# A change to a kernel

A Trainium2 kernel in Tile. Each change is traced through the code before it is run; then its result is given, and at the end why.

## The inputs

From the reference program:

~~~python
D_MODEL = 1024
BATCH = 1
SEQ = 1024
DEPTH = 2
HEAD_DIM = 64
DSW_GROUPS = ((128, 1), (512, 4), (2048, 16))
DSW_HEADS_PER_GROUP = 4
DSW_HEADS = DSW_HEADS_PER_GROUP * len(DSW_GROUPS)
SB_HEADS = D_MODEL // (4 * HEAD_DIM)
W_A = DSW_HEADS * HEAD_DIM
W_B = SB_HEADS * HEAD_DIM
OUT_A = DSW_HEADS_PER_GROUP * HEAD_DIM
OUT_B = W_B
N_IN = 3 * W_A + 3 * W_B + 2 * D_MODEL
BLOCK = 128
D_FF = 2816
CONV_WIDTH = 3
RMS_EPS = 1e-6
kernel_name = "hybrid_dilated_stickbreaking_gated_block"
_drawn_inputs = setup_inputs
def setup_inputs(seed: int = 0) -> dict:
    key = jax.random.key(seed)
    ks = jax.random.split(key, 12)
    f32 = jnp.float32
    x = jax.random.normal(ks[0], (BATCH, SEQ, D_MODEL), f32)
    norm1 = 1.0 + 0.05 * jax.random.normal(ks[1], (DEPTH, D_MODEL), f32)
    w_in = jax.random.normal(ks[2], (DEPTH, D_MODEL, N_IN), f32) * D_MODEL ** -0.5
    b_gate = 0.01 * jax.random.normal(ks[3], (DEPTH, 2 * D_MODEL), f32)
    w_br = jax.random.normal(ks[4], (DEPTH, OUT_A + OUT_B, D_MODEL), f32) * OUT_A ** -0.5
    w_o = jax.random.normal(ks[5], (DEPTH, D_MODEL, D_MODEL), f32) * D_MODEL ** -0.5
    norm2 = 1.0 + 0.05 * jax.random.normal(ks[6], (DEPTH, D_MODEL), f32)
    w_up = jax.random.normal(ks[7], (DEPTH, D_MODEL, 2 * D_FF), f32) * D_MODEL ** -0.5
    conv_w = jax.random.normal(ks[8], (DEPTH, CONV_WIDTH, D_FF), f32) * CONV_WIDTH ** -0.5
    conv_b = 0.01 * jax.random.normal(ks[9], (DEPTH, D_FF), f32)
    w_down = jax.random.normal(ks[10], (DEPTH, D_FF, D_MODEL), f32) * D_FF ** -0.5
    norm_f = 1.0 + 0.05 * jax.random.normal(ks[11], (D_MODEL,), f32)
    return {"x": x, "norm1": norm1, "w_in": w_in, "b_gate": b_gate, "w_br": w_br, "w_o": w_o,
            "norm2": norm2, "w_up": w_up, "conv_w": conv_w, "conv_b": conv_b, "w_down": w_down,
            "norm_f": norm_f}
def setup_inputs(seed=0):
    import zlib
    import numpy as np
    out = dict(_drawn_inputs(seed))
    spreads = {}
    factors = {'b_gate': 25.687, 'conv_b': 7.577}
    for name, (base, spread) in spreads.items():
        noise = np.random.default_rng([zlib.crc32(name.encode()), seed]).standard_normal(out[name].shape)
        drawn = base * np.exp(spread * noise) if base else spread * noise
        out[name] = __import__('jax').numpy.asarray(drawn.astype(out[name].dtype))
    for name, factor in factors.items():
        out[name] = (out[name] * factor).astype(out[name].dtype)
    return out
~~~

## The kernel

This version passes the check below. Parts that the changes do not touch are left out, as marked.

~~~python
import concourse.bass as bass
import concourse.tile as tile
from concourse import mybir
from concourse._compat import with_exitstack
from concourse.masks import make_identity
F32 = mybir.dt.float32
F32R = mybir.dt.float32r
I32 = mybir.dt.int32
BF16 = mybir.dt.bfloat16
AF = mybir.ActivationFunctionType
ALU = mybir.AluOpType
PSUM = bass.MemoryType.PSUM
DRAM = bass.MemoryType.DRAM
P = 128
T = 1024
D = 1024
KD = D // P
HF = 512
DFF = 2816
NF = DFF // P
W_A = 768
OFF_QA, OFF_KA, OFF_VA = 0, W_A, 2 * W_A
OFF_QB, OFF_KB, OFF_VB = 2304, 2560, 2816
OFF_G = 3072
SCALE = 0.125
FAR = 1e30
SLOPES = [2.0 ** (-8.0 * h / 12) for h in range(1, 13)]
EPS = 1e-6
# ... lines 29 to 34 stand in the diff
    return ap.bitcast(F32)
@with_exitstack
def trunk_kernel(ctx, tc, x, norm1, w_in, b_gate, w_br, w_o, norm2, w_up, conv_w, conv_b, w_down, norm_f, out, depth=None, probe=None):
    nc = tc.nc
    act, dve, pe, pool = nc.scalar, nc.vector, nc.tensor, nc.gpsimd
    depth = depth or norm1.shape[0]
    xin, yout = x[0], out[0]
    cp = ctx.enter_context(tc.tile_pool(name="cp", bufs=1))
    sb = ctx.enter_context(tc.tile_pool(name="sb", bufs=1))
    ps = ctx.enter_context(tc.tile_pool(name="ps", bufs=2, space=PSUM))
    dr = ctx.enter_context(tc.tile_pool(name="dr", bufs=1, space=DRAM))
    ident = cp.tile([P, P], F32, name="ident")
    make_identity(nc, ident)
# ... lines 48 to 56 left out
    def masks():
        t = [sb.tile([P, 256], F32, tag="pt", bufs=PT, name=f"msk{i}") for i in range(3)]
        pool.memset(t[0][:, 0:P], 0.0)
        pool.affine_select(t[0][:, 0:P], t[0][:, 0:P], [[-1, P]], ALU.is_gt, -FAR, base=0, channel_multiplier=1)
        dve.tensor_copy(mask_b, t[0][:, 0:P])
        pool.iota(t[1], [[-1, 256]], base=P, channel_multiplier=1, allow_small_or_imprecise_dtypes=True)
        pool.affine_select(t[1], t[1], [[-1, 256]], ALU.is_ge, FAR, base=P, channel_multiplier=1)
        pool.affine_select(t[2], t[1], [[1, 256]], ALU.is_ge, FAR, base=0, channel_multiplier=-1)
        dve.tensor_copy(base0, t[2])
        rem = sb.tile([P, 256], I32, tag="pt", bufs=PT, name="rem")
        pool.iota(rem, [[-1, 256]], base=256, channel_multiplier=1)
        dve.tensor_scalar(rem, rem, 3, None, ALU.bitwise_and)
        dve.tensor_copy(t[0], rem)
        dve.tensor_scalar(t[0], t[0], FAR, None, ALU.mult)
        dve.tensor_tensor(base2, t[1], t[0], ALU.add)
    g1 = cp.tile([P, 1, KD], F32, name="g1")
    g2 = cp.tile([P, 1, KD], F32, name="g2")
    bg = cp.tile([P, 1, 16], F32, name="bg")
    cw = cp.tile([P, 3, NF], F32, name="cw")
# ... lines 76 to 90 stand in the diff
    df = [dr.tile([4, T], F32, name=f"df{i}") for i in range(2)]
    def bank(tag, name):
        return ps.tile([P, 512], F32, tag=tag, name=name)
    def small(name, dtype=F32):
        return sb.tile([P, 512], dtype, tag="pt", bufs=PT, name=name)
    def big(name, dtype=F32):
        return sb.tile([P, 2, T], dtype, tag="e8", bufs=6, name=name)
    def split(hi, lo, src):
        act.copy(hi, src)
        dve.tensor_tensor(lo, src, f32(hi), ALU.subtract)
    def weights(src, cols):
        per = 512 // cols
        got = []
        src = src.rearrange("(k p) n -> p k n", p=P)
        for r in range(0, KD, per):
            raw = sb.tile([P, per, cols], F32, tag="wr", bufs=NRAW, name="w_raw")
            nc.sync.dma_start(raw, src[:, r : r + per, :])
            hi = sb.tile([P, per, cols], F32R, tag="wh", bufs=4, name="w_hi")
            lo = sb.tile([P, per, cols], F32R, tag="wl", bufs=4, name="w_lo")
            split(hi, lo, raw)
            got += [(hi[:, i, :], lo[:, i, :]) for i in range(per)]
        return got
    def product(o, pairs, first=True, last=True):
        n = len(pairs)
        quantum = 2 * 512 // o.shape[-1]
        for i, ((lh, ll), (rh, rl)) in enumerate(pairs):
            pe.matmul(o, lh, rh, start=(first and i == 0), stop=False)
            pe.matmul(o, lh, rl, start=False, stop=False)
            pe.matmul(o, ll, rh, start=False, stop=(last and i == n - 1))
            if i % quantum == quantum - 1 and i < n - 1:
                yield
    def drive(side, main, ratio, lead=0):
        due = 0.0
        for _ in range(lead):
            next(main, 0)
        for _ in side:
            due += ratio
            while due >= 1.0:
                due -= 1.0
                if next(main, 0) == 0:
# ... lines 131 to 153 stand in the diff
                self.now = None
        def advance(self, rate):
            self.due += rate
            while self.due >= 1.0:
                self.due -= 1.0
                if not self.step():
                    self.due = 0.0
        def until(self, names):
            while not set(names) <= self.done:
                assert self.step(), (names, self.done)
        def finish(self):
# ... lines 165 to 170 stand in the diff
                sc, micro = make()
                for f in sc:
                    f()
                    dense.advance(rate)
                dense.done.add(name + "s")
            dense.until(rest)
# ... lines 177 to 187 stand in the diff
                if pending and set(pending[1]) <= dense.done:
# ... lines 189 to 194 stand in the diff
                if nxt and j >= at:
                    nxt.pop(0)()
                    at += gap
                    if not nxt:
                        dense.done.add(items[i + 1][0] + "s")
# ... lines 200 to 206 stand in the diff
            if nxt:
                for f in nxt:
                    f()
                    dense.advance(rate)
                dense.done.add(items[i + 1][0] + "s")
            micro = nmicro
    H = [[None, None], [None, None]]
    def h_part(n, k):
        return H[n][0][:, k, :], H[n][1][:, k, :]
    def new_h(n):
        H[n] = [
            sb.tile([P, KD, HF], F32R, tag=f"hh{n}", name=f"hh{n}"),
            sb.tile([P, KD, HF], F32R, tag=f"hl{n}", name=f"hl{n}"),
        ]
    X = [None, None]
    def new_x(n):
        X[n] = sb.tile([P, KD, HF], F32, tag=f"x{n}", name=f"x{n}")
    ACC = [None, None]
    def norm_add(n, e):
        if e == 0:
            ACC[n] = sb.tile([P, 2, HF], F32, tag="ql", bufs=2, name="nrm")
        acc, sq = ACC[n][:, 0, :], ACC[n][:, 1, :]
        act.activation(sq if e else acc, X[n][:, e, :], AF.Square)
        if e:
            pool.tensor_tensor(acc, acc, sq, ALU.add)
    def norm(n, gain):
        acc = ACC[n][:, 0, :]
        ss = sb.tile([P, 8], F32, tag="ss", bufs=2, name="ss")
        tot = bank("t", "nrm_t")
        for c in range(4):
            pe.matmul(tot[:, c : c + 1], acc[:, c * P : (c + 1) * P], ones, start=True, stop=True, skip_group_check=True)
        yield
        act.activation(ss[:, 0:4], tot[:, 0:4], AF.Sqrt, bias=eps[:, 0:1], scale=1.0 / D)
        dve.reciprocal(ss[:, 4:8], ss[:, 0:4])
        rb = bank("t", "nrm_b")
        for c in range(4):
            pe.matmul(rb[:, c * P : (c + 1) * P], ss[:, 4 + c : 5 + c].to_broadcast([P, P]), ident, start=True, stop=True, skip_group_check=True)
        yield
        new_h(n)
        for e in range(KD):
            hf = small("hf")
            dve.scalar_tensor_tensor(hf, X[n][:, e, :], gain[:, e : e + 1], rb, ALU.mult, ALU.mult)
            hi, lo = H[n][0][:, e, :], H[n][1][:, e, :]
            act.copy(hi, hf)
            (pool if e % 2 else dve).tensor_tensor(lo, hf, f32(hi), ALU.subtract)
            if e < KD - 1:
# ... lines 253 to 260 stand in the diff
                t = 2 * m + j
                n, c = t // 4, t % 4
                tok = slice(c, HF, 4) if tiled else slice(c * P, (c + 1) * P)
                pairs = []
                for k in range(KD):
                    hh, hl = h_part(n, k)
                    pairs.append(((hh[:, tok], hl[:, tok]), w[k]))
                yield from product(o[:, j * 256 : (j + 1) * 256], pairs)
                if j == 0:
                    yield
            ov = o.rearrange("p (j h c) -> p j h c", j=2, h=4)
            vv = vt[:, 2 * m : 2 * m + 2, :, :]
            act.copy(vv[:, :, :, 0:64], ov)
            dve.tensor_tensor(vv[:, :, :, 64:128], ov, f32(vv[:, :, :, 0:64]), ALU.subtract)
            yield
    def view(t, tiled, n):
        if tiled:
            return t.rearrange("p (r n j) -> p n r j", r=4, n=2)[:, n, :, :]
        return t[:, n * HF : (n + 1) * HF]
    def grid(o, tiled):
        return o.rearrange("p (j r) -> p r j", r=4) if tiled else o
    def keys_half(kt, w, n, tiled):
        o = bank("ps", "k_ps")
        yield from product(o, [(w[k], h_part(n, k)) for k in range(KD)])
        og = grid(o, tiled)
        ka, kb = view(kt[:, 0, :], tiled, n), view(kt[:, 1, :], tiled, n)
        act.copy(ka[0:64], og[0:64])
        act.copy(kb[64:128], og[64:128])
        dve.tensor_tensor(ka[64:128], og[0:64], f32(ka[0:64]), ALU.subtract)
        dve.tensor_tensor(kb[0:64], og[64:128], f32(kb[64:128]), ALU.subtract)
        yield
    def queries_half(q, w, n, tiled, scale):
        qt, ql = q
        o = bank("ps", "q_ps")
        yield from product(o, [(w[k], h_part(n, k)) for k in range(KD)])
        og = grid(o, tiled)
        qa, qb, qv = (view(a, tiled, n) for a in (qt[:, 0, :], qt[:, 1, :], ql))
        for q2, src in ((qa, og[0:64]), (qb, og[64:128])):
            act.mul(q2[0:64], src, scale)
            act.mul(q2[64:128], src, scale)
        dve.scalar_tensor_tensor(qv[0:64], og[0:64], scale, f32(qa[0:64]), ALU.mult, ALU.subtract)
# ... lines 302 to 321 stand in the diff
    def scores(o, s, q, k, qs, ks):
        qt, ql = q
        r = slice(64 * s, 64 * s + 64)
        pe.matmul(o, qt[:, s, qs], k[:, s, ks], start=True, stop=False, skip_group_check=True)
        pe.matmul(o, ql[r, qs], k[r, s, ks], start=False, stop=True, skip_group_check=True)
    def parts(src, n, name):
        hi, lo = small(name + "h", F32R), small(name + "l", F32R)
        with tc.high_priority(offset=AHEAD):
            split(hi[:, :n], lo[:, :n], src[:, :n])
        return hi, lo
    def fold(dst, o):
        n = o.shape[-1]
        tmp = small("fold")
        with tc.high_priority(offset=AHEAD):
            act.copy(tmp[0:64, :n], o[64:128, :])
            dve.tensor_tensor(dst, o[0:64, :], tmp[0:64, :n], ALU.add)
    def stick_item(pr, s, qp):
        if "ob" not in R:
            R["ob"] = big("ob")
        q, k, vt, ob = R["qb", pr], R["kb", pr], R["vb"], R["ob"]
        hd = 2 * pr + s
        rows, st, shared = {}, {}, {}
        def score(a):
            i = 2 * qp + a
            L = P * (i + 1)
            bt = rows[a] = sb.tile([P, T], F32, tag="p4", bufs=4, name="beta")
# ... lines 348 to 363 left out
        def turn(kb):
            tp = bank("t", "sb_t")
            todo = blocks(kb)
# ... lines 367 to 389 left out
    def near_item(pr, s):
        if s == 0:
            R["st0", pr] = sb.tile([P, 2, 2, 8], F32, tag="st0", bufs=2, name="st0")
        if "on" not in R:
            R["on"] = big("on")
        q, k, vt, on, st = R["q0", pr], R["k0", pr], R["v0"], R["on"], R["st0", pr]
        slot = 2 * pr + s
        got, shared = {}, {}
        def score(m):
# ... lines 399 to 402 left out
                got[m // 2] = sb.tile([P, T], F32, tag="p4", bufs=4, name="p0")
            z = bank("s", "z0")
            todo = []
# ... lines 406 to 416 left out
        def turn(i, some):
            tp = bank("t", "t0")
# ... lines 419 to 425 left out
        def apply(i, some, n, first, last):
# ... lines 427 to 442 left out
            if last:
                fold(on[64 * s : 64 * s + 64, pr, n * HF : (n + 1) * HF], o)
                if s == 1 and n == 1:
                    tp = bank("t", "st0_t")
                    pe.transpose(tp[0:32, 0:P], st.rearrange("p a s b -> p (a s b)"), ident)
                    row = sb.tile([32, P], F32, tag="pt", bufs=PT, name="st0_r")
                    act.copy(row, tp[0:32, 0:P])
                    nc.sync.dma_start(dn[pr].rearrange("c (b p) -> (c b) p", p=P), row)
        micro = []
# ... lines 452 to 467 left out
    def far_item(pr, s, r, share):
        slot = 2 * pr + s
        qk = [(R["q1", pr], R["k1", pr]), (R["q2", pr], R["k2", pr])]
        if s == 0 and r == 0:
            R["st1", pr] = sb.tile([P, 2, 2, 2, 4], F32, tag="st1", bufs=2, name="st1")
            R["ot", pr] = None
        st = R["st1", pr]
        shared = {}
        def score():
# ... lines 477 to 481 left out
            pt = shared["p"] = sb.tile([P, T], F32, tag="p4", bufs=4, name="p1")
# ... lines 483 to 487 left out
            for n in range(2):
                flat = pt[:, 256:768] if n else pt[:, 0:256]
# ... lines 490 to 496 left out
        def turn(g):
            pt = shared["p"]
            tp = bank("t", "t1")
# ... lines 500 to 503 left out
        def apply(g):
# ... lines 505 to 511 left out
            if r % 2 == 1 and g == 1:
                if R["ot", pr] is None:
                    R["ot", pr] = sb.tile([P, T], F32, tag="ot", name="ot")
# ... lines 515 to 518 left out
    def join(pr):
        st, on, ot = R["st1", pr], R["on"], R["ot", pr]
# ... lines 521 to 529 left out
        dve.tensor_tensor(w[:, 3, :], w[:, 1, :], nat[:, 1, :], ALU.mult)
        dve.tensor_tensor(w[:, 4, :], w[:, 2, :], far_[:, 1, :], ALU.mult)
        dve.tensor_tensor(w[:, 3, :], w[:, 3, :], w[:, 4, :], ALU.add)
        dve.reciprocal(w[:, 5, :], w[:, 3, :])
        dve.tensor_tensor(f[:, 0, :], w[:, 1, :], w[:, 5, :], ALU.mult)
        dve.tensor_tensor(f[:, 1, :], w[:, 2, :], w[:, 5, :], ALU.mult)
        nc.sync.dma_start(tok_view(df[pr]), f.rearrange("j a (s n r) -> j (a s) n r", s=2, n=2))
        fn = sb.tile([P, T], F32, tag="p4", bufs=4, name="fn")
        ft = sb.tile([P, T], F32, tag="p4", bufs=4, name="ft")
        for a, t in enumerate((fn, ft)):
            for s in range(2):
                nc.sync.dma_start(t[64 * s : 64 * s + 64, :], df[pr][2 * a + s, :].partition_broadcast(64))
        dve.tensor_tensor(on[:, pr, :], on[:, pr, :], fn, ALU.mult)
        for n in range(2):
            src = ot.rearrange("p (r n j) -> p n j r", r=4, n=2)[:, n]
            fv = ft.rearrange("p (n j r) -> p n j r", n=2, r=4)[:, n]
            dve.tensor_tensor(fv, src, fv, ALU.mult)
        dve.tensor_tensor(on[:, pr, :], on[:, pr, :], ft, ALU.add)
    def gate(l, c):
# ... lines 549 to 554 stand in the diff
            t = small("gt")
            act.activation(t, o, AF.Identity, bias=bg[:, 0, cc : cc + 1])
            nc.sync.dma_start(gs[e, n, :, ab, :], t)
# ... lines 558 to 605 stand in the diff
            for i in range(8):
                needs = ["b1"] if pr else []
                items.append((f"B{pr}{i}", needs, [], RATE[0], lambda pr=pr, i=i: stick_item(pr, i // 4, i % 4)))
        for pr in range(2):
            for s in range(2):
                items.append((f"N{pr}{s}", [f"0{pr}"], ["v0"], RATE[1], lambda pr=pr, s=s: near_item(pr, s)))
        for pr in range(2):
            share = {}
            for i in range(8):
                if i % 4 == 0:
                    share = {}
                items.append((f"T{pr}{i}", [f"1{pr}", f"2{pr}"], ["v1", "v2"], RATE[2 + pr], lambda pr=pr, i=i, share=share: far_item(pr, i // 4, i % 4, share)))
        attend(dense, items)
        dense.finish()
# ... lines 620 to 628 stand in the diff
            hi, lo = big("oh_" + nm, F32R), big("ol_" + nm, F32R)
            for n in range(2):
                for c in range(2):
                    sl = slice(n * HF, (n + 1) * HF)
                    split(hi[:, c, sl], lo[:, c, sl], src[:, c, sl])
            oh[nm] = (hi, lo)
        todo = [(n, e) for n in range(2) for e in range(KD)]
        gts, wbs, late = {}, [], []
        def gate_in(i):
            if i < len(todo):
                n, e = todo[i]
                gt = gts[i] = sb.tile([P, 2, HF], F32, tag="p4", bufs=4, name="gin")
                nc.sync.dma_start(gt, gs[e, n])
# ... lines 642 to 658 stand in the diff
        for i, (n, e) in enumerate(todo):
            sl = slice(n * HF, (n + 1) * HF)
            if e == 0:
                new_h(n)
            if e % 2 == 0:
                wb = wbs.pop(0)
                branch_in(i + 2)
# ... lines 666 to 672 stand in the diff
                dve.tensor_tensor(gt[:, ab, :], gt[:, ab, :], o, ALU.mult)
            m = small("mrg")
            pool.tensor_tensor(m, gt[:, 0, :], gt[:, 1, :], ALU.add)
            late.append((n, e, m))
# ... lines 677 to 688 stand in the diff
        def conv(j, n, o, halo):
            tap = [cw[:, i, j : j + 1] for i in range(3)]
            c = small("cv")
            act.activation(c, o, AF.Identity, bias=cb[:, 0, j : j + 1], scale=tap[2])
            dve.scalar_tensor_tensor(c[:, 1:], o[:, 0 : HF - 1], tap[1], c[:, 1:], ALU.mult, ALU.add)
            dve.scalar_tensor_tensor(c[:, 2:], o[:, 0 : HF - 2], tap[0], c[:, 2:], ALU.mult, ALU.add)
            if n == 0:
                dve.tensor_copy(halo, o[:, HF - 2 : HF])
            else:
                dve.scalar_tensor_tensor(c[:, 0:1], halo[:, 1:2], tap[1], c[:, 0:1], ALU.mult, ALU.add)
# ... lines 699 to 720 stand in the diff
                lo = sb.tile([P, D], F32R, tag="p4", bufs=4, name="wd_lo")
            else:
                both = big("wd", F32R)
                hi, lo = both[:, 0, :], both[:, 1, :]
            for c in (slice(0, 512), slice(512, 1024)):
                raw = sb.tile([P, 512], F32, tag="wr", bufs=NRAW, name="wd_raw")
                nc.sync.dma_start(raw, w_down[l][j * P : (j + 1) * P, c])
                split(hi[:, c], lo[:, c], raw)
            W[j] = (hi, lo)
        def down(js, n, e, sub=slice(0, HF)):
            ec = slice(e * P, (e + 1) * P)
            sl = slice(n * HF + sub.start, n * HF + sub.stop)
            o = bank("t" if e % 2 else "o", "d_ps")[:, : sub.stop - sub.start]
            for _ in product(o, [((W[j][0][:, ec], W[j][1][:, ec]), (G[j][:, 0, sl], G[j][:, 1, sl])) for j in js]):
                pass
            dve.tensor_tensor(X[n][:, e, sub], X[n][:, e, sub], o, ALU.add)
        sizes = [GRP] * ((NF - 4) // GRP) + [4]
        groups, at = [], 0
# ... lines 739 to 756 stand in the diff
            for e in range(KD):
                down(js, 0, e)
                norm_add(0, e)
            nc.sync.dma_start(xs[0], X[0])
            def second():
                for e in range(KD):
                    down(js, 1, e)
                    norm_add(1, e)
                    yield
            drive(norm(0, g1[:, 0, :]), second(), 0.7, 2)
            nc.sync.dma_start(xs[1], X[1])
            return norm(1, g1[:, 0, :])
        return go
    def leave(down, js):
        gf = sb.tile([P, D], F32, tag="ot", name="gf")
        nc.sync.dma_start(gf, norm_f.partition_broadcast(P))
        def quarter(u):
            for e in range(KD):
                down(js, u // 2, e, slice(256 * (u % 2), 256 * (u % 2) + 256))
                yield
        def store(u):
            for c in range(2):
                n, t0 = u // 2, 256 * (u % 2) + c * P
                ss = sb.tile([P, 8], F32, tag="ss", bufs=2, name="ss")
                y = sb.tile([P, 2, HF], F32, tag="ql", bufs=2, name="y")
                tps = []
                for d2 in range(2):
                    tp = bank("s" if c else "ps", "y_t")
                    for d in range(4):
                        pe.transpose(tp[:, d * P : (d + 1) * P], X[n][:, 4 * d2 + d, t0 : t0 + P], ident)
                    act.activation(y[:, d2, :], tp, AF.Square, accum_out=ss[:, d2 : d2 + 1])
                    tps.append(tp)
                    yield
                dve.tensor_tensor(ss[:, 2:3], ss[:, 0:1], ss[:, 1:2], ALU.add)
                act.activation(ss[:, 3:4], ss[:, 2:3], AF.Sqrt, bias=eps[:, 0:1], scale=1.0 / D)
                dve.reciprocal(ss[:, 4:5], ss[:, 3:4])
                for d2 in range(2):
                    dve.scalar_tensor_tensor(y[:, d2, :], tps[d2], ss[:, 4:5], gf[:, d2 * HF : (d2 + 1) * HF], ALU.mult, ALU.mult)
                nc.sync.dma_start(yout[n * HF + t0 : n * HF + t0 + P, :], y.rearrange("p a b -> p (a b)"))
        for _ in quarter(0):
            pass
        for u in range(1, 4):
            g = quarter(u)
            next(g)
            next(g)
            drive(store(u - 1), g, 1.0)
        for _ in store(3):
            pass
    def first():
# ... lines 806 to 811 stand in the diff
                t0 = n * HF + c * P
                xr = sb.tile([P, T], F32, tag="p4", bufs=4, name="xr")
                nc.sync.dma_start(xr, xin[t0 : t0 + P, :])
                if n == 0 and c == 0:
                    nc.sync.dma_start(gb, norm1[0].partition_broadcast(P))
                sq = sb.tile([P, T], F32, tag="ql", bufs=2, name="xsq")
                ss = sb.tile([P, 8], F32, tag="ss", bufs=2, name="ss")
# ... lines 819 to 826 stand in the diff
                    tv = tp.rearrange("p (e t) -> p e t", e=4)
                    hi, lo = (h[:, e0 : e0 + 4, c * P : (c + 1) * P] for h in H[n])
# ... lines 829 to 842 stand in the diff
        for l in range(depth):
            pending = mixer(l, pending)
            pending = ffn(l, pending, enter(l + 1) if l + 1 < depth else leave)
_INS = ["x", "norm1", "w_in", "b_gate", "w_br", "w_o", "norm2", "w_up", "conv_w", "conv_b", "w_down", "norm_f"]
def kernel(**inputs):
    import numpy as np
    import concourse.bacc as bacc
    from concourse.bass_utils import run_bass_kernel_spmd
    nc = bacc.Bacc("TRN2", target_bir_lowering=False, num_devices=1)
    arrays, args = {}, []
    for name in _INS:
        a = np.ascontiguousarray(inputs[name])
        arrays[f"in_{name}_dram"] = a
        args.append(nc.dram_tensor(f"in_{name}_dram", a.shape, mybir.dt.from_np(a.dtype), kind="ExternalInput").ap())
    args.append(nc.dram_tensor("out_0_dram", (1, T, D), F32, kind="ExternalOutput").ap())
# ... lines 858 to 861 left out
~~~

## The check

Each version is built for the chip and then run in the instruction-level simulator with its race detector on. The run must end, and the outputs must be finite and agree with the reference within bounds. A version can fail by a data race, a semaphore race, a deadlock, NaN or inf, wrong values, a read of memory that it has not written, or a refusal by the build. The simulator fills memory that was never written with NaN and refuses most reads of bytes that still belong to an earlier tile. Tile gives a tile its slot at its first write; tiles of one tag take their slots in the order in which the code first writes them, while other ready work may be reordered; a deadlock over slots is found when the kernel is built.

## Change 1, to the kernel above

~~~diff
--- before.py
+++ after.py
@@ -29,6 +29,7 @@
 GRP = 2
 NRAW = 2
 PT = 5
+WARM = 12
 RATE = (0.7, 0.85, 1.0, 1.2)
 AHEAD = 200
 def f32(ap):
@@ -76,15 +77,12 @@
     cb = cp.tile([P, 1, NF], F32, name="cb")
     def columns(dst, src):
         rows = src.shape[0] * (src.shape[1] // P)
-        flat = src.rearrange("a (c p) -> (a c) p", p=P)
-        d2 = dst.rearrange("p a c -> p (a c)")
-        for r0 in range(0, rows, P):
-            n = min(P, rows - r0)
-            raw = sb.tile([P, P], F32, tag="pt", bufs=PT, name="raw_c")
-            nc.sync.dma_start(raw[:n, :], flat[r0 : r0 + n, :])
-            pt = ps.tile([P, 512], F32, tag="t", name="pt_c")
-            pe.transpose(pt[:, :n], raw[:n, :], ident[:n, :n])
-            dve.tensor_copy(d2[:, r0 : r0 + n], pt[:, :n])
+        raw = sb.tile([P, P], F32, tag="pt", bufs=PT, name="raw_c")
+        nc.sync.dma_start(raw[:rows, :], src.rearrange("a (c p) -> (a c) p", p=P))
+        yield
+        pt = ps.tile([P, 512], F32, tag="t", name="pt_c")
+        pe.transpose(pt[:, :rows], raw[:rows, :], ident[:rows, :rows])
+        dve.tensor_copy(dst.rearrange("p a c -> p (a c)"), pt[:, :rows])
     xs = [dr.tile([P, KD, HF], F32, name=f"xs{n}") for n in range(2)]
     gs = dr.tile([KD, 2, P, 2, HF], F32, name="gs")
     dn = [dr.tile([4, T], F32, name=f"dn{i}") for i in range(2)]
@@ -131,23 +129,35 @@
                     due = -1e9
         for _ in main:
             pass
-    def chain(*gens):
-        for g in gens:
-            yield from g
+    def relay(*units):
+        units = list(units)
+        if units:
+            next(units[0])
+        for i, u in enumerate(units):
+            if i + 1 < len(units):
+                next(units[i + 1])
+            yield from u
     class Dense:
         def __init__(self):
-            self.main, self.fill, self.done, self.now = [], [], set(), None
+            self.main, self.fill, self.done = [], [], set()
+            self.now = self.nxt = None
             self.due = 0.0
+        def choose(self):
+            if self.main and self.main[0][1] <= self.done:
+                name, _, gen = self.main.pop(0)
+            elif self.fill:
+                name, gen = None, self.fill.pop(0)
+            else:
+                return None
+            next(gen)
+            return name, gen
         def step(self):
             while True:
                 if self.now is None:
-                    if self.main and self.main[0][1] <= self.done:
-                        name, _, gen = self.main.pop(0)
-                    elif self.fill:
-                        name, gen = None, self.fill.pop(0)
-                    else:
+                    self.now = self.nxt or self.choose()
+                    if self.now is None:
                         return False
-                    self.now = (name, gen)
+                    self.nxt = self.choose()
                 if next(self.now[1], 0) != 0:
                     return True
                 self.done.add(self.now[0])
@@ -165,6 +175,7 @@
             while self.step():
                 pass
     def attend(dense, items):
+        late = None
         for i, (name, first, rest, rate, make) in enumerate(items):
             if i == 0:
                 dense.until(first)
@@ -177,11 +188,14 @@
             seq = []
             for m, (t, p) in enumerate(micro):
                 seq.append(t)
+                if m == 0 and late:
+                    seq.append(late)
                 if m >= 1:
                     seq.append(micro[m - 1][1])
-            seq.append(micro[-1][1])
-            nxt = []
-            nmicro = None
+            def late(f=micro[-1][1], name=name):
+                f()
+                dense.done.add(name)
+            nxt, nmicro = [], None
             pending = items[i + 1] if i + 1 < len(items) else None
             def begin():
                 nonlocal pending, nxt, nmicro
@@ -189,6 +203,9 @@
                     nxt, nmicro = pending[4]()
                     pending = None
             begin()
+            if pending or i + 1 == len(items):
+                seq.append(late)
+                late = None
             gap = max(1.0, len(seq) * 0.7 / max(1, len(nxt)))
             at = 0.0
             for j, f in enumerate(seq):
@@ -200,7 +217,6 @@
                     dense.advance(rate)
                 f()
                 dense.advance(rate)
-            dense.done.add(name)
             if pending:
                 dense.until(pending[1])
                 begin()
@@ -253,8 +269,9 @@
                 yield
     R = {}
     def values(key, l, off, tag, tiled):
+        w = weights(w_in[l][:, off : off + 256], 256)
+        yield
         vt = R[key] = sb.tile([P, 8, 4, P], F32R, tag=tag, name="v_" + tag)
-        w = weights(w_in[l][:, off : off + 256], 256)
         for m in range(4):
             o = bank("ps", "v_ps")
             for j in range(2):
@@ -302,20 +319,23 @@
         dve.scalar_tensor_tensor(qv[64:128], og[64:128], scale, f32(qb[64:128]), ALU.mult, ALU.subtract)
         yield
     def keys(key, l, off, tiled):
+        w = weights(w_in[l][:, off : off + P], P)
+        yield
         kt = R[key] = big("kt", F32R)
-        w = weights(w_in[l][:, off : off + P], P)
         for n in range(2):
             yield from keys_half(kt, w, n, tiled)
     def queries(key, l, off, tiled, scale):
+        w = weights(w_in[l][:, off : off + P], P)
+        yield
         q = R[key] = (big("qt", F32R), sb.tile([P, T], F32R, tag="ql", bufs=2, name="ql"))
-        w = weights(w_in[l][:, off : off + P], P)
         for n in range(2):
             yield from queries_half(q, w, n, tiled, scale)
     def keys_queries(kk, kq, l, offk, offq, scale):
+        wk = weights(w_in[l][:, offk : offk + P], P)
+        wq = weights(w_in[l][:, offq : offq + P], P)
+        yield
         kt = R[kk] = big("kt", F32R)
         q = R[kq] = (big("qt", F32R), sb.tile([P, T], F32R, tag="ql", bufs=2, name="ql"))
-        wk = weights(w_in[l][:, offk : offk + P], P)
-        wq = weights(w_in[l][:, offq : offq + P], P)
         for n in range(2):
             yield from keys_half(kt, wk, n, False)
             yield from queries_half(q, wq, n, False, scale)
@@ -549,6 +569,7 @@
         ab, e = c % 2, c // 2
         cc = ab * KD + e
         w = weights(w_in[l][:, OFF_G + cc * P : OFF_G + (cc + 1) * P], P)
+        yield
         for n in range(2):
             o = bank("ps", "g_ps")
             yield from product(o, [(w[k], h_part(n, k)) for k in range(KD)])
@@ -558,48 +579,54 @@
             yield
     def wo_chunk(l, n, e):
         w = weights(w_o[l][:, e * P : (e + 1) * P], P)
+        yield
         o = bank("ps", "o_ps")
         yield from product(o, [(w[k], h_part(n, k)) for k in range(KD)])
         dve.tensor_tensor(X[n][:, e, :], X[n][:, e, :], o, ALU.add)
         norm_add(n, e)
         yield
-    def residual_in(n):
-        for c in range(4):
-            xr = sb.tile([P, T], F32, tag="p4", bufs=4, name="xr")
-            t0 = n * HF + c * P
-            nc.sync.dma_start(xr, xin[t0 : t0 + P, :])
-            for e0 in (0, 4):
-                tp = bank("ps" if e0 else "s", "x_t")
-                for e in range(4):
-                    pe.transpose(tp[:, e * P : (e + 1) * P], xr[:, (e0 + e) * P : (e0 + e + 1) * P], ident)
-                dst = X[n][:, e0 : e0 + 4, c * P : (c + 1) * P]
-                if e0:
-                    act.copy(dst, tp.rearrange("p (e t) -> p e t", e=4))
-                else:
-                    dve.tensor_copy(dst, tp.rearrange("p (e t) -> p e t", e=4))
+    def residual_in():
+        for n in range(2):
+            for c in range(4):
+                xr = sb.tile([P, T], F32, tag="ot", name="xr")
+                t0 = n * HF + c * P
+                nc.sync.dma_start(xr, xin[t0 : t0 + P, :])
+                yield
+                for e0 in (0, 4):
+                    tp = bank("ps", "x_t")
+                    for e in range(4):
+                        pe.transpose(tp[:, e * P : (e + 1) * P], xr[:, (e0 + e) * P : (e0 + e + 1) * P], ident)
+                    act.copy(X[n][:, e0 : e0 + 4, c * P : (c + 1) * P], tp.rearrange("p (e t) -> p e t", e=4))
+                yield
     def mixer(l, pending):
         R.clear()
         if l == 0:
-            head = chain(values("vb", l, OFF_VB, "x0", False), keys_queries(("kb", 0), ("qb", 0), l, OFF_KB, OFF_QB, SCALE))
+            head = relay(values("vb", l, OFF_VB, "x0", False), keys_queries(("kb", 0), ("qb", 0), l, OFF_KB, OFF_QB, SCALE))
         else:
-            head = chain(keys_queries(("kb", 0), ("qb", 0), l, OFF_KB, OFF_QB, SCALE), values("vb", l, OFF_VB, "x0", False))
+            head = relay(keys_queries(("kb", 0), ("qb", 0), l, OFF_KB, OFF_QB, SCALE), values("vb", l, OFF_VB, "x0", False))
         drive(pending, head, 2.0 if l == 0 else 0.7, 0 if l == 0 else 2)
-        setup(l)
-        def kq(name, pr, ok, oq, tiled, scale):
-            return chain(keys(("k" + name, pr), l, ok, tiled), queries(("q" + name, pr), l, oq, tiled, scale))
+        if l == 0:
+            masks()
         dense = Dense()
         dense.fill = [gate(l, c) for c in range(16)]
+        def kq(name, pr, after, off, tiled, scale):
+            offk, offq = (OFF_KB, OFF_QB) if name == "b" else (OFF_KA, OFF_QA)
+            return [
+                (None, after, keys(("k" + name, pr), l, offk + off, tiled)),
+                (name + str(pr), after, queries(("q" + name, pr), l, offq + off, tiled, scale)),
+            ]
         dense.main = [
-            ("b1", set(), kq("b", 1, OFF_KB + P, OFF_QB + P, False, SCALE)),
+            (None, set(), setup(l)),
+            *kq("b", 1, set(), P, False, SCALE),
             ("v0", set(), values("v0", l, OFF_VA, "x1", False)),
-            ("00", {"B07s"}, kq("0", 0, OFF_KA, OFF_QA, False, -SCALE)),
-            ("01", {"B17s"}, kq("0", 1, OFF_KA + P, OFF_QA + P, False, -SCALE)),
+            *kq("0", 0, {"B07s"}, 0, False, -SCALE),
+            *kq("0", 1, {"B17s"}, P, False, -SCALE),
             ("v1", {"B17"}, values("v1", l, OFF_VA + 256, "x0", True)),
-            ("10", {"N01s"}, kq("1", 0, OFF_KA + 256, OFF_QA + 256, True, -SCALE)),
-            ("20", {"N11s"}, kq("2", 0, OFF_KA + 512, OFF_QA + 512, True, -SCALE)),
+            *kq("1", 0, {"N01s"}, 256, True, -SCALE),
+            *kq("2", 0, {"N11s"}, 512, True, -SCALE),
             ("v2", {"N11"}, values("v2", l, OFF_VA + 512, "x1", True)),
-            ("11", {"T07s"}, kq("1", 1, OFF_KA + 256 + P, OFF_QA + 256 + P, True, -SCALE)),
-            ("21", {"T07s"}, kq("2", 1, OFF_KA + 512 + P, OFF_QA + 512 + P, True, -SCALE)),
+            *kq("1", 1, {"T07s"}, 256 + P, True, -SCALE),
+            *kq("2", 1, {"T07s"}, 512 + P, True, -SCALE),
         ]
         items = []
         for pr in range(2):
@@ -620,9 +647,7 @@
         on, ob = R["on"], R["ob"]
         for n in range(2):
             new_x(n)
-            if l == 0:
-                residual_in(n)
-            else:
+            if l:
                 nc.sync.dma_start(X[n], xs[n])
         oh = {}
         for nm, src in (("b", ob), ("a", on)):
@@ -642,17 +667,15 @@
                 act.activation(gt, gt, AF.Sigmoid)
         def branch_in(i):
             if i < len(todo):
-                e, wb = todo[i][1], []
+                e, wb = todo[i][1], big("br_w", F32R)
                 for q in range(2):
                     raw = sb.tile([P, 2, 256], F32, tag="wr", bufs=NRAW, name="br_raw")
                     nc.sync.dma_start(raw, w_br[l].rearrange("(k p) n -> p k n", p=P)[:, 2 * q : 2 * q + 2, e * P : (e + 2) * P])
-                    hi = sb.tile([P, 2, 256], F32R, tag="wh", bufs=4, name="br_hi")
-                    lo = sb.tile([P, 2, 256], F32R, tag="wl", bufs=4, name="br_lo")
-                    split(hi, lo, raw)
-                    wb.append((hi, lo))
-                wbs.append(wb)
+                    split(*(wb[:, h, 512 * q : 512 * q + 512].rearrange("p (k n) -> p k n", k=2) for h in range(2)), raw)
+                wbs.append([[wb[:, h, 512 * q : 512 * q + 512].rearrange("p (k n) -> p k n", k=2) for h in range(2)] for q in range(2)])
         def merged(n, e, m):
             split(H[n][0][:, e, :], H[n][1][:, e, :], m)
+        residual = residual_in() if l == 0 else iter(())
         branch_in(0)
         for i in range(3):
             gate_in(i)
@@ -666,7 +689,7 @@
             gt = gts.pop(i)
             ec = slice((e % 2) * P, (e % 2 + 1) * P)
             for ab, nm in enumerate("ab"):
-                o = bank(("s", "t", "o", "ps")[2 * (i % 2) + ab], "br_ps")
+                o = bank("st"[ab], "br_ps")
                 (wh, wl), (xh, xl) = wb[ab], oh[nm]
                 for _ in product(o, [((wh[:, c, ec], wl[:, c, ec]), (xh[:, c, sl], xl[:, c, sl])) for c in range(2)]):
                     pass
@@ -677,12 +700,10 @@
             if len(late) > 1:
                 merged(*late.pop(0))
             gate_in(i + 3)
+            next(residual, None)
         merged(*late.pop(0))
-        for e in range(KD):
-            for _ in wo_chunk(l, 0, e):
-                pass
-        second = chain(*[wo_chunk(l, 1, e) for e in range(KD)])
-        drive(norm(0, g2[:, 0, :]), second, 2.5, 4)
+        both = relay(*[wo_chunk(l, n, e) for n in range(2) for e in range(KD)])
+        drive(norm(0, g2[:, 0, :]), both, 2.5, 36)
         return norm(1, g2[:, 0, :])
     def ffn(l, pending, final):
         G, W = {}, {}
@@ -699,22 +720,35 @@
                 dve.scalar_tensor_tensor(c[:, 0:2], halo, tap[0], c[:, 0:2], ALU.mult, ALU.add)
             act.activation(c, c, AF.Gelu)
             return c
-        def up(j, order=((0, 0), (0, 1), (1, 0), (1, 1))):
-            gt = G[j] = big("gt", F32R)
-            halo = sb.tile([P, 2], F32, tag="halo", bufs=2, name="halo")
-            w, cs = {}, {}
-            for vv, n in order:
-                if vv not in w:
-                    w[vv] = weights(w_up[l][:, vv * DFF + j * P : vv * DFF + (j + 1) * P], P)
-                o = bank("s" if vv else "ps", "u_ps")
-                yield from product(o, [(w[vv][k], h_part(n, k)) for k in range(KD)])
-                if vv == 0:
-                    cs[n] = conv(j, n, o, halo)
-                else:
-                    sl = slice(n * HF, (n + 1) * HF)
-                    dve.tensor_tensor(cs[n], cs[n], o, ALU.mult)
-                    split(gt[:, 0, sl], gt[:, 1, sl], cs[n])
-                yield
+        def begin(j):
+            G[j] = big("gt", F32R)
+            return sb.tile([P, 2], F32, tag="halo", bufs=2, name="halo")
+        def part(j, vv, n, w, cs, halo):
+            o = bank("s" if vv else "ps", "u_ps")
+            yield from product(o, [(w[k], h_part(n, k)) for k in range(KD)])
+            if vv == 0:
+                cs[n] = conv(j, n, o, halo)
+            else:
+                sl = slice(n * HF, (n + 1) * HF)
+                dve.tensor_tensor(cs[n], cs[n], o, ALU.mult)
+                split(G[j][:, 0, sl], G[j][:, 1, sl], cs[n])
+            yield
+        def up_weights(j, vv):
+            return weights(w_up[l][:, vv * DFF + j * P : vv * DFF + (j + 1) * P], P)
+        def up_first():
+            w = [up_weights(0, 0), up_weights(0, 1)]
+            yield
+            halo, cs = begin(0), {}
+            for n in range(2):
+                for vv in range(2):
+                    yield from part(0, vv, n, w[vv], cs, halo)
+        def up(j, vv, cs={}):
+            w = up_weights(j, vv)
+            yield
+            if vv == 0:
+                cs["halo"] = begin(j)
+            for n in range(2):
+                yield from part(j, vv, n, w, cs, cs["halo"])
         def wdown(j, i):
             if i < 2:
                 hi = sb.tile([P, D], F32R, tag="p4", bufs=4, name="wd_hi")
@@ -739,18 +773,24 @@
         for z in sizes:
             groups.append(list(range(at, at + z)))
             at += z
-        drive(pending, up(0, ((0, 0), (1, 0), (0, 1), (1, 1))), 0.7, 2)
+        def down_all(js):
+            for i, j in enumerate(js):
+                wdown(j, i)
+            yield
+            for n in range(2):
+                for e in range(KD):
+                    down(js, n, e)
+                    yield
+        units = [up_first()]
         for gi, js in enumerate(groups):
             for i, j in enumerate(js):
                 if j:
-                    for _ in up(j):
-                        pass
+                    units += [up(j, 0), up(j, 1)]
                 if i == 0 and gi:
-                    for n in range(2):
-                        for e in range(KD):
-                            down(groups[gi - 1], n, e)
-            for i, j in enumerate(js):
-                wdown(j, i)
+                    units.append(down_all(groups[gi - 1]))
+        drive(pending, relay(*units), 0.7, 2)
+        for i, j in enumerate(groups[-1]):
+            wdown(j, i)
         return final(down, groups[-1])
     def enter(l):
         def go(down, js):
@@ -806,6 +846,9 @@
         gb = sb.tile([P, T], F32, tag="ot", name="gb")
         warm = sb.tile([P, 8], F32, tag="ss", bufs=2, name="warm")
         act.activation(warm[:, 0:1], eps, AF.Sqrt)
+        wp = bank("t", "warm")
+        for _ in range(WARM):
+            pe.matmul(wp[:, 0:P], ident, ident, start=True, stop=True)
         for n in range(2):
             new_h(n)
             for c in range(4):
@@ -819,8 +862,9 @@
                 act.activation(sq, xr, AF.Square, accum_out=ss[:, 0:1])
                 act.activation(ss[:, 1:2], ss[:, 0:1], AF.Sqrt, bias=eps[:, 0:1], scale=1.0 / D)
                 dve.reciprocal(ss[:, 2:3], ss[:, 1:2])
-                dve.scalar_tensor_tensor(xr, xr, ss[:, 2:3], gb, ALU.mult, ALU.mult)
                 for e0 in (0, 4):
+                    hd = slice(e0 * P, (e0 + 4) * P)
+                    dve.scalar_tensor_tensor(xr[:, hd], xr[:, hd], ss[:, 2:3], gb[:, hd], ALU.mult, ALU.mult)
                     tp = bank("s", "x_t")
                     for e in range(4):
                         pe.transpose(tp[:, e * P : (e + 1) * P], xr[:, (e0 + e) * P : (e0 + e + 1) * P], ident)
@@ -829,14 +873,16 @@
                     split(hi, lo, tv)
                 yield
     def setup(l):
-        if l == 0:
-            masks()
+        todo = [columns(g2, norm2[l : l + 1]), columns(bg, b_gate[l : l + 1]), columns(cw, conv_w[l]), columns(cb, conv_b[l : l + 1])]
         if l + 1 < depth:
-            columns(g1, norm1[l + 1 : l + 2])
-        columns(g2, norm2[l : l + 1])
-        columns(bg, b_gate[l : l + 1])
-        columns(cw, conv_w[l])
-        columns(cb, conv_b[l : l + 1])
+            todo.append(columns(g1, norm1[l + 1 : l + 2]))
+        for t in todo:
+            next(t)
+        yield
+        for t in todo:
+            for _ in t:
+                pass
+        yield
     with tc.manual_schedule(engines={mybir.EngineType.PE}):
         pending = first()
         next(pending)
~~~

### Trace

1. Hunks in order.
 - `WARM = 12`, and `columns` becomes a generator (tag `pt`, bank `t`).
 - `relay` replaces `chain`; `Dense` gets `choose` and a prestarted `nxt`.
 - `attend` defers each item's last apply as `late`.
 - `values`, `keys`, `queries`, `keys_queries`, `gate` and `wo_chunk` load weights (`wr`, `wh`, `wl`), then yield.
 - `residual_in` becomes a generator on `ot` and bank `ps`.
 - `setup` moves into `dense.main`.
 - Branch weights move to `e8`, and `br_ps` uses banks `s`/`t`.
 - `wo_chunk` runs in one relay, lead 36.
 - `up` is split into units, and `down_all` loads `p4` early.
 - Warm matmuls are added, and the norm multiply in `first` is halved.

2. Weight lookahead. Does loading the next unit's weights early jam `wh` (4 slots)? A 128-column load has `per = 4`, so 2 tiles; a 256-column load has 4. For `relay(values, keys_queries)` that is 4 live plus 4 wanted. Tile 5 waits for the `values` matmuls. Those matmuls stand before any `keys_queries` matmul in the fixed PE order and need only tiles 1 to 4, H, `vt` and banks. The running unit first-writes no `wh`, `wl` or `wr` after the lookahead, so nothing it needs queues behind tile 5. `up_first` (4) then `up(1,0)` (2) has the same shape. The wait ends.

3. Step counts against H. A 512-wide product has quantum 2 and 3 yields, plus one at the end: 4 per half. In the ffn, `norm(1)` yields 2 + 7 = 9 times; 9 × 0.7 gives 6 steps, plus lead 2 makes 8. `up_first` with n=0 takes vv=0 (4) and vv=1 (4), exactly 8, so its n=1 starts after `norm(1)` has ended. The relay's hidden first yields add no visible step. At layer 0 the head gets 2 steps per side yield, one token block each, one block behind `first`, as the visible counts give. Layer 1's head also has 8 steps, covering keys and queries of n=0 only.

4. `drive(norm(0, ...), both, 2.5, 36)`. Eight n=0 chunks of 4 yields are 32; `norm_add(0,7)` is issued before the 32nd returns. Lead 36 therefore completes `ACC[0]` and one n=1 chunk before `norm` reads it. `new_h(0)` follows the last n=0 read of the old H[0].

5. `setup`. Five `raw_c` tiles at layer 0 take all five `pt` slots, and PE transposes wait on them. Could a live `parts` pair, freed only by a later PE apply, close a cycle? `choose` starts `setup`, then starts b1's keys, and the same `step` call runs the transposes. The first `step` comes when `due` reaches 1: 0.7 after the first score, 1.4 after the second. `score(a)` with `rows[a]` and `i = 2*qp + a` indicates two scores for B00, so the step falls before any `turn`. The list `sc` itself and lines 348-363 are left out; the printed lines give no `pt` tile held there. The masks' four `pt` tiles have earlier, non-PE readers. Row counts are 8, 16, 66, 22 and 8, all at most 128, so dropping the row loop loses nothing.
 `bg` is written before any gate, since `setup` heads `main`. `g2`, `cw` and `cb` are rewritten after the previous layer's ffn code.

6. `late`. Is order kept? The next seq is t0, late, t1, p0, so an item's last apply precedes the next item's first apply. Live `parts` tiles there number 4, plus `fold`'s one: 5, the same as t2, p1 in a near item. `def late(f=..., name=name)` binds by default argument, and the old `late` is appended before the rebinding. The final item appends its own.

7. Waits on a deferred name. `v1` needs `B17`, `v2` needs `N11`, and T00 has `rest` v1, v2, checked by `dense.until(rest)` before its seq. Could N11 be deferred past that check? Deferral needs `begin()` at N11's start to find "10" and "20" done. "20" waits on `N11s`, added a little past the middle of N10's seq; its two units take 16 steps at 0.85 per micro-step, about 19 entries, besides unfinished work ahead. A tail that long needs a seq of about 40 entries. The micro list is left out, but eight rows per item, grouped by `some`, point well below that. So `pending` remains, `late` goes into N11's own seq, `N11` is added, then `until(["10","20"])` and v2 proceed. For N00, `rest` is v0, which has no such need; `v1` gets B17 inside N00.

8. `join` runs in T07's own seq, since "11" and "21" wait on `T07s` and take 32 steps. `R["st1", pr]` and `R["ot", pr]` are keyed by pair, and pair 1's `ot` is first written by a later apply. `p4` then holds at most T07's row plus `fn` and `ft`: 3. T10's turns do not depend on `join`. Lines 515-529 are left out.

9. Branch weights in `e8` (6). The four `oh`/`ol` tiles stay; `ob` and `on` end with the splits, leaving two. At i=0 w0 and w1 are live; at i=2 w2 takes w0's slot after i=1's last matmul; the last trip is alike. `wb[:, h, 512*q:512*q+512]` as `(k n)` with k=2 gives [P,2,256], matching `raw`; `wb[ab]` unpacks hi, lo.

10. `residual_in`. Eight chunks with two yields make 16; the loop calls `next` 16 times, so the last copy into `X[1]` is issued at i=15, before the first `wo_chunk`. `ot` has one slot; each xr's transposes precede the next load. ScalarE reading PSUM is allowed by the Trainium skill's PSUM page.

11. ffn. `cs={}` is one dict per `ffn` call; `up(j,1)` runs whole after `up(j,0)`, and a prestart stops before touching `cs`, so `halo` and `cs[n]` are the right ones. `down_all` takes 4 `p4` tiles after the previous group's matmuls in order. At the end G18 to G21 plus two `wd` tiles make 6 `e8`.

12. Warm matmuls write one bank of tag `t`, unread, from a written `ident`. In `first`, `xr` is scaled half by half, each before its own transposes.

13. No fault is established. The riskiest new access is the five `raw_c` loads into all of `pt`, closed by `setup` being first in `main` and its transposes issued in the same `step` before any `turn`. Second is v2 waiting on `N11`, closed by `if pending or i + 1 == len(items)`. The forecast is a pass, with remaining doubt over a stall or build-time assertion in unseen micro lists.

Verdict before the run: it passes the check (chance of passing: 77 in 100).

### Result

The version passed the check.

## Why change 1 passed

A near version read memory that it had not written, or went out of bounds:

~~~text
RuntimeError: Attempt to read data for sbuf tensor mask_b_77 (id: 10) accessed memory that's uninitialized
~~~

From that version to this one:

~~~diff
--- before.py
+++ after.py
@@ -606,4 +606,6 @@
             head = relay(keys_queries(("kb", 0), ("qb", 0), l, OFF_KB, OFF_QB, SCALE), values("vb", l, OFF_VB, "x0", False))
         drive(pending, head, 2.0 if l == 0 else 0.7, 0 if l == 0 else 2)
+        if l == 0:
+            masks()
         dense = Dense()
         dense.fill = [gate(l, c) for c in range(16)]
@@ -872,6 +874,4 @@
                 yield
     def setup(l):
-        if l == 0:
-            masks()
         todo = [columns(g2, norm2[l : l + 1]), columns(bg, b_gate[l : l + 1]), columns(cw, conv_w[l]), columns(cb, conv_b[l : l + 1])]
         if l + 1 < depth:
~~~

The easiest place to break is the move of `setup(l)` into `dense.main`. It is now a generator, so its body runs only when `Dense.choose` starts it, inside a `step`. `attend` reaches the first item B00 with `first` empty, so `dense.until(first)` makes no step. Then `f()` runs a score, and only afterwards does `dense.advance(rate)` add 0.7; `due` first reaches 1 (1.4) after a second advance. Whatever the first score reads must therefore be written earlier in the traced code. The masks are: `mixer` calls `if l == 0: masks()` before `dense = Dense()`, so `dve.tensor_copy(mask_b, t[0][:, 0:P])` precedes every score.

The near version left `masks()` inside the lazy `setup`. Its message says `mask_b_77` was read uninitialized. It names no reading instruction; likely it is the first stick score, whose lines are left out. Before the change `setup(l)` was a plain call, which protected the masks.

What stays lazy is needed later: `bg` by gates, taken from `fill` after `setup` heads `main`, and `g1`, `g2`, `cw`, `cb` after `attend`. The deciding rule, that a read traced ahead of its writer gets unwritten memory, comes from the code order and the message.

On a chip. No chip run of this version is shown, and a pass in the simulator leaves that open.

The trace in hindsight. The forecast was right, but the deciding place was missed. Step 5 came nearest: it counted the first `step` at 1.4, after two advances, and so showed that lazy `setup` starts behind a score. It applied this only to the `pt` slots and to `bg`, `g2`, `cw` and `cb`; for the masks it considered slot readers, not whether `mask_b` is written before the first score. Step 13 accordingly named another access as riskiest.

Steps 5 to 8 rest partly on left-out lines: the score list, the `parts` tiles held, the length of N10's micro list, and `join`. The pass settles the stall and build-time doubts of step 13 for this build, without confirming the guessed lengths.

To carry over. When an eager setup call becomes a generator run by a rate-driven filler, list every tile it writes and check that each first reader is traced after the filler's step that writes it; a tile read earlier, like `mask_b` here, must be written outside it, or the filler must be run past that step first.
